# A change to a kernel

A Trainium2 kernel in raw Bass. Each change is traced through the code before it is run; then its result is given, and at the end why.

## The inputs

From the reference program:

~~~python
D_MODEL = 1024
BATCH = 1
SEQ = 512
DEPTH = 2
N_GROUPS = 4
GROUP_WIDTH = D_MODEL // N_GROUPS
D_MIX = N_GROUPS * GROUP_WIDTH
HEAD_DIM = 64
N_HEADS_G = GROUP_WIDTH // HEAD_DIM
RWKV_LORA = 32
RWKV_DECAY_SCALE = math.exp(-0.5)
RWKV_LNX_EPS = 64e-5
RWKV_IN = 3 * GROUP_WIDTH + 2 * RWKV_LORA
RWKV_COLS = RWKV_IN + GROUP_WIDTH
BRANCH_COLS = 4 * GROUP_WIDTH
W_IN_COLS = RWKV_COLS + 3 * BRANCH_COLS
CONV_WIDTH = 3
MOBA_BLOCK = 256
MOBA_TOPK = 3
MOBA_QBLOCK = 128
RET_CHUNK = 128
REL_BUCKETS = 32
REL_MAX_DIST = 128
NORM_EPS = 1e-6
kernel_name = "hymba_style_rwkv7_conv_moba_retnet_hybrid"
_drawn_inputs = setup_inputs
def setup_inputs(seed: int = 0) -> dict:
    key = jax.random.key(seed)
    ks = jax.random.split(key, 17)
    f32 = jnp.float32
    nrm = lambda k, shape: jax.random.normal(k, shape, f32)
    G, L = GROUP_WIDTH, RWKV_LORA
    return {
        "x": nrm(ks[0], (BATCH, SEQ, D_MODEL)),
        "norm_w": 1.0 + 0.02 * nrm(ks[1], (DEPTH, D_MODEL)),
        "w_in": nrm(ks[2], (DEPTH, D_MODEL, W_IN_COLS)) * D_MODEL ** -0.5,
        "w_out": nrm(ks[3], (DEPTH, D_MIX, D_MODEL)) * D_MIX ** -0.5,
        "rwkv_mu": jax.random.uniform(ks[4], (DEPTH, RWKV_IN), f32),
        "rwkv_w0": 0.5 * nrm(ks[5], (DEPTH, G)),
        "rwkv_w2": nrm(ks[6], (DEPTH, L, G)) * 0.5 * L ** -0.5,
        "rwkv_a0": 0.5 * nrm(ks[7], (DEPTH, G)),
        "rwkv_a2": nrm(ks[8], (DEPTH, L, G)) * 0.5 * L ** -0.5,
        "rwkv_k_k": 0.85 + 0.05 * nrm(ks[9], (DEPTH, G)),
        "rwkv_k_a": 1.0 + 0.05 * nrm(ks[10], (DEPTH, G)),
        "rwkv_r_k": 0.1 * nrm(ks[11], (DEPTH, N_HEADS_G, HEAD_DIM)),
        "rwkv_lnx_w": 1.0 + 0.02 * nrm(ks[12], (DEPTH, G)),
        "rwkv_lnx_b": 0.02 * nrm(ks[13], (DEPTH, G)),
        "conv_w": nrm(ks[14], (DEPTH, CONV_WIDTH, G)) * CONV_WIDTH ** -0.5,
        "rel_bias": 0.5 * nrm(ks[15], (REL_BUCKETS, N_HEADS_G)),
        "final_norm_w": 1.0 + 0.02 * nrm(ks[16], (D_MODEL,)),
    }
def setup_inputs(seed=0):
    import zlib
    import numpy as np
    out = dict(_drawn_inputs(seed))
    spreads = {}
    factors = {'rwkv_k_k': 8.0,
     'rwkv_lnx_w': 6.953,
     'rwkv_lnx_b': 6.882,
     'final_norm_w': 8.165,
     'rel_bias': 3.522}
    for name, (base, spread) in spreads.items():
        noise = np.random.default_rng([zlib.crc32(name.encode()), seed]).standard_normal(out[name].shape)
        drawn = base * np.exp(spread * noise) if base else spread * noise
        out[name] = __import__('jax').numpy.asarray(drawn.astype(out[name].dtype))
    for name, factor in factors.items():
        out[name] = (out[name] * factor).astype(out[name].dtype)
    return out
~~~

## The kernel

This version passes the check below. Parts that the changes do not touch are left out, as marked.

~~~python
import math
from contextlib import ExitStack
import numpy as np
import concourse.bass as bass
from concourse import mybir
F32 = mybir.dt.float32
F32R = mybir.dt.float32r
I32 = mybir.dt.int32
U8 = mybir.dt.uint8
ALU = mybir.AluOpType
ACT = mybir.ActivationFunctionType
AX_X = mybir.AxisListType.X
P = 128
DEPTH = 2
T = 512
D = 1024
G = 256
HEADS = 4
N = 64
NT = T // P
KT = D // P
CH = 64
NCH = T // CH
MATS = NT * HEADS
# ... lines 25 to 31 left out
LEVELS = [16, 32]
RAW, HI, LO = 3, 3, 3
DIST = T + P
RWKV, CONV, MOBA, RET = 0, 1088, 2112, 3136
TILE_COLS = {"wa": 768, "rwkv_g0": 832, "rwkv_g1": 960}
for _base, _names in ((RWKV, ("r", "k", "v")), (CONV, ("cb", "cc", "ch", "conv_g")),
                      (MOBA, ("mq", "mk", "mv", "moba_g")), (RET, ("rq", "rk", "rv", "ret_g"))):
    for _i, _n in enumerate(_names):
        for _p in range(2):
            TILE_COLS[f"{_n}{_p}"] = _base + G * _i + P * _p
TILES = ["k0", "k1", "wa", "r0", "r1", "v0", "v1", "rwkv_g0", "rwkv_g1",
# ... lines 43 to 48 stand in the diff
N_ROWS, N_PAR = 27, 35
MU_ROW = {"r0": 0, "r1": 1, "k0": 2, "k1": 3, "v0": 4, "v1": 5, "wa": 6}
MUC, HW0, HA0, KA2, KA1 = 0, 7, 9, 11, 13
N_DER = 15
CONSTS = [("ident", 128), ("eps", 2), ("one", 1), ("head_mean", 128), ("all_mean", 1), ("rot", 128), ("causal", 128),
          ("score_mask", 320), ("eye64", 64), ("k_decay", 16),
          ("chunk_reset", 512), ("cos", 512), ("sin", 512)]
COL, _at = {}, 0
for _n, _w in CONSTS:
# ... lines 58 to 64 stand in the diff
          ("kk_norm",), ("lora_tanh",), ("shift", "r1"), ("lora",), ("shift", "v0"), ("decay_scan",), ("shift", "v1"),
          ("decay_exp",), ("gate", "rwkv", 0), ("factors",), ("gate", "rwkv", 1)]
    s += [("copy", "rq0"), ("copy", "rq1"), ("bonus",), ("rotate", "rq0"), ("to_rows", "v"), ("copy", "rk0"), ("rotate", "rq1"),
          ("to_rows", "kap"), ("copy", "rk1"), ("rotate", "rk0"), ("to_rows", "bet"), ("copy", "rv0"), ("rotate", "rk1"),
          ("to_rows", "alp"), ("copy", "rv1"), ("scores", 0), ("scores", 1), ("to_rows", "rv"), ("gate", "ret", 0),
          ("scores", 2), ("scores", 3), ("gate", "ret", 1)]
    halves = []
    for kind, job in [("copy", j) for j in ("mq0", "mq1", "mk0", "mk1", "mv0", "mv1")] + [(("gate", "moba", 0), 0), (("gate", "moba", 1), 0)] \
            + [(("conv_c", 0), 0), (("conv_c", 1), 0), (("conv_h", 0), 0), (("conv_h", 1), 0), (("conv_b", 0), 0), (("conv_b", 1), 0),
               (("gate", "conv", 0), 0), (("gate", "conv", 1), 0)]:
# ... lines 75 to 102 stand in the diff
    s += [("split_y", k) for k in Y_ORDER[2:6]] + [("conv_out",)] + [("split_y", k) for k in Y_ORDER[6:]] + [("project_out", m) for m in range(KT)]
    return s
def project_name(step):
    kind = step[0]
    if kind == "gate":
        return f"{step[1]}_g{step[2]}"
    if kind in ("conv_c", "conv_h", "conv_b"):
        return {"conv_c": "cc", "conv_h": "ch", "conv_b": "cb"}[kind] + str(step[1])
    return step[1]
Y_ORDER = [6, 7, 4, 5, 0, 1, 2, 3]
STEPS = layer_steps()
def bank_jobs():
    pro = [("norm_cols", 7, 1)] + [(f"x_in{m}", m, 1) for m in range(KT)] + [("params0", 3, 1), ("params1", 4, 1)]
    layer = []
# ... lines 117 to 125 left out
    for step in STEPS:
        kind = step[0]
# ... lines 128 to 152 left out
        elif kind == "scores":
            for p in range(2):
                for hh in range(2):
                    any6(f"scores{step[1]}{p}{hh}")
# ... lines 157 to 166 stand in the diff
            g = step[1]
            if g == 2 or g == 10:
                layer.append((f"moba_y{g // 10}", 4, 1))
# ... lines 170 to 173 left out
        elif kind == "chunk_b":
            layer += [("b0", 5, 1), ("b1", 6, 1)]
        elif kind == "chunk_uw":
            layer += [(f"uw{t}", (7, 5, 6, 7)[t], 1) for t in range(NT)]
# ... lines 178 to 188 stand in the diff
            layer += [("y20", 5, 1), ("y21", 6, 1)]
        elif kind == "retain":
            i = step[1]
# ... lines 192 to 207 left out
def trunk_kernel(nc, x, norm_w, w_in, w_out, rwkv_mu, rwkv_w0, rwkv_w2, rwkv_a0, rwkv_a2, rwkv_k_k,
# ... lines 209 to 231 left out
    with ExitStack() as ctx:
# ... lines 233 to 236 left out
        act_hi = sb("act_hi", [P, KT, T], F32R)
        act_lo = sb("act_lo", [P, KT, T], F32R)
# ... lines 239 to 241 left out
        PG = 1040
# ... lines 243 to 246 left out
        par = sb("params", [P, DEPTH, N_PAR])
# ... lines 248 to 261 left out
        R, K, V, TH, TA, KN, PI = (pair(i) for i in (0, 1, 2, 3, 4, 5, 7))
# ... lines 263 to 268 left out
        rows = {n: page(i).rearrange("p (t c) -> p t c", t=NT)
                for n, i in (("bet", 13), ("kap", 14), ("v", 15), ("mv", 2), ("rv", 23))}
        SC = pages[:, 16 * PG:16 * PG + MATS * 320].rearrange("p (m c) -> p m c", m=MATS)
        MQ, MK = pair(4), pair(7)
        Ti, TiT, Xm = (page(i).rearrange("p (m c) -> p m c", m=MATS) for i in (3, 5, 6))
# ... lines 274 to 286 left out
        GT, HP, ST = (page(i).rearrange("p (a c i) -> p a c i", a=2, c=NCH) for i in (5, 3, 6))
        RSB, PB, PT = pair(1), pair(1), pair(10)
        Y1 = pair(24)
        CU = pages[:, 23 * PG:24 * PG].rearrange("p (a t) -> p a t", a=2)
        CA = pair(12)
        LNS, RY, RSQ = pair(11), pair(8), pair(24)
        sem = {}
        def s(name):
            if name not in sem:
                sem[name] = ctx.enter_context(nc.semaphore(name))
            return sem[name]
# ... lines 298 to 307 left out
        def at(name, layer, n=None):
            return s(name), layer * SIGNALS[name] + (SIGNALS[name] if n is None else n)
        def full(job, layer):
            b, nf, _, _ = locate(job, layer)
            return bank_full[b], nf + 1
        def read(job, layer, n=None):
            b, _, nr, readers = locate(job, layer)
            return bank_read[b], nr + (readers if n is None else n)
        def ps(job, layer):
            return bank[locate(job, layer)[0]]
        def done(job, layer):
            return bank_read[locate(job, layer)[0]]
# ... lines 320 to 324 left out
        def _(sp):
# ... lines 326 to 436 left out
        def _(pool):
# ... lines 438 to 448 left out
            for i in range(DEPTH * n_stream):
# ... lines 450 to 452 left out
                if i >= HI:
                    before = divmod(i - HI, n_stream)
# ... lines 455 to 459 left out
                if i >= LO:
                    before = divmod(i - LO, n_stream)
# ... lines 462 to 468 left out
        def _(pe):
            mm = pe.matmul
            def begin(job, layer):
                b, nf, nr, _ = locate(job, layer)
                if nr > 0:
                    pe.wait_ge(bank_read[b], nr)
                return bank[b]
            def end(ins, job, layer):
                ins.then_inc(bank_full[locate(job, layer)[0]], 1)
# ... lines 478 to 504 left out
            for layer in range(DEPTH):
                begun = set()
                def product(job, n):
                    i = layer * len(STREAM) + STREAM.index(job)
                    if n == 0:
# ... lines 510 to 523 stand in the diff
                    begun.add(job)
                    for n in range(KT // 2):
                        product(job, n)
                def second_half(job):
# ... lines 528 to 554 left out
                def gate(group, p):
# ... lines 556 to 580 left out
                def to_rows(what):
                    src = {"v": V, "kap": PI, "bet": TA, "alp": AR[:, 0], "mv": MVRAW, "rv": MVRAW}[what]
                    for p in range(2):
                        if what in ("mv", "rv"):
                            pe.wait_ge(*read(f"{what}{p}", layer))
                        elif what == "v":
                            pe.wait_ge(*read(f"v{p}", layer))
                        else:
                            pe.wait_ge(*at({"kap": "kappa", "bet": "beta", "alp": "alpha"}[what], layer))
# ... lines 590 to 593 left out
                def scores(t):
                    if t == 0:
                        pe.wait_ge(*at("rho", layer))
                    for p in range(2):
                        for hh in range(2):
# ... lines 599 to 607 left out
                            end(ins, job, layer)
                def inverse_x(n):
                    for g in range(2):
                        if n == LEVELS[0]:
# ... lines 612 to 641 stand in the diff
                    end(mm(b[:, :], const("rot"), RRAW[:, int(job[-1]), :], start=True, stop=True), f"rot_{job}", layer)
                def attend(g):
                    if 2 <= g:
# ... lines 645 to 655 left out
                    if 1 <= g <= 16:
                        pe.wait_ge(*at("prob_norm", layer, g))
# ... lines 658 to 680 left out
                def chunk_uw():
                    for q in range(2):
                        pe.wait_ge(*read(f"rows_alp{q}", layer))
                        pe.wait_ge(*read(f"b{q}", layer))
                        pe.wait_ge(*read(f"yt{LEVELS[-1]}_{q}", layer))
                    for t in range(NT):
# ... lines 687 to 691 left out
                        end(ins, f"uw{t}", layer)
                def chunk_g():
                    for t in range(NT):
                        pe.wait_ge(*read(f"uw{t}", layer))
# ... lines 696 to 732 stand in the diff
                            pe.wait_ge(*read(j, layer))
                        pe.wait_ge(*at("first_state", layer))
                    else:
                        pe.wait_ge(*read(f"chain{c - 1}", layer))
# ... lines 737 to 742 left out
                def chunk_y():
                    pe.wait_ge(*read(f"chain{NCH - 2}", layer))
# ... lines 745 to 753 left out
                def retain(i):
                    if i == 0:
                        pe.wait_ge(*at("rotated", layer))
# ... lines 757 to 770 left out
                def ln_mean():
# ... lines 772 to 775 left out
                def ln_var():
                    for p in range(2):
                        pe.wait_ge(*at("ln_sq", layer, p + 1))
                        b = begin(f"var{p}", layer)
                        end(mm(b[:, :], head_mean, LNS[:, p, :], start=True, stop=True), f"var{p}", layer)
                def ret_stat():
                    for p in range(2):
                        pe.wait_ge(*at("ret_sq", layer, p + 1))
                        b = begin(f"ret_ms{p}", layer)
                        end(mm(b[:, :], head_mean, RSQ[:, p, :], start=True, stop=True), f"ret_ms{p}", layer)
                def project_out(m):
                    project(f"out{m}")
                    for n in (m - 1, m) if m == KT - 1 else (m - 1,) if m > 0 else ():
                        if layer == DEPTH - 1:
                            row(n)
# ... lines 791 to 797 stand in the diff
                for name, *args in STEPS:
                    if name in run:
                        run[name](*args)
        @block.scalar
        def _(act):
            go = act.activation
# ... lines 804 to 808 left out
            for t in range(NT):
                act.wait_ge(s(f"x_loaded{t}"), 16)
                go(page(12), page(17 + t), ACT.Square, scale=D ** -0.5, accum_out=mean_sq[:, t:t + 1]).then_inc(s("x_mean"), 1)
                act.wait_ge(s("x_mean"), t + 1)
            go(root, mean_sq, ACT.Sqrt, bias=const("eps")[:, 0:1]).then_inc(s("root"), 1)
            for m in range(1, KT, 2):
                act.wait_ge(*full(f"x_in{m}", -1))
                go(XY[:, m, :], ps(f"x_in{m}", -1)[:, :], ACT.Copy).then_inc(done(f"x_in{m}", -1), 1)
            def square_x(layer, m):
# ... lines 818 to 820 left out
                go(half(24, m % 2), XY[:, m, :], ACT.Square).then_inc(s("x_sq"), 1)
            for layer in range(DEPTH + 1):
                if layer > 0:
                    act.wait_ge(*full("stat", layer - 1))
                    go(root, ps("stat", layer - 1)[:, 0:NT], ACT.Sqrt, bias=const("eps")[:, 0:1]).then_inc(done("stat", layer - 1), 1)
# ... lines 826 to 870 left out
                def gate(group, p):
# ... lines 872 to 891 left out
                def to_rows(what):
# ... lines 893 to 907 left out
                def inverse_x(n):
                    for g in range(2):
                        act.wait_ge(*full(f"x{n}_{g}", layer))
                        if n > LEVELS[0]:
                            act.wait_ge(*full(f"yt{n // 2}_{g}", layer))
                        go(Xm[:, 8 * g:8 * g + 8, :], ps(f"x{n}_{g}", layer)[:, :].rearrange("p (m c) -> p m c", m=8), ACT.Copy)\
                            .then_inc(done(f"x{n}_{g}", layer), 1)
                def attend(g):
                    if 1 <= g <= 16:
                        w = ((g - 1) % NT + 1) * P
                        act.wait_ge(*full(f"pt{g - 1}", layer))
                        go(PT[:, g % 2, 0:w], ps(f"pt{g - 1}", layer)[:, 0:w], ACT.Copy).then_inc(done(f"pt{g - 1}", layer), 1)
                    if g <= 15:
                        pb = PB[:, g % 2, 0:(g % NT + 1) * P]
                        act.wait_ge(*at("logit_max", layer, g + 1))
                        go(pb, pb, ACT.Exp, bias=small[:, g % 2:g % 2 + 1], accum_out=small[:, 2 + g % 2:3 + g % 2]).then_inc(s("prob"), 1)
                def conv_c(p):
# ... lines 925 to 927 left out
                    go(CU[:, p, 2:T + 2], ps(f"cc{p}", layer)[:, :], ACT.Copy).then_inc(done(f"cc{p}", layer), 1)
# ... lines 929 to 933 left out
                def chunk_uw():
                    for t in range(NT):
                        act.wait_ge(*full(f"uw{t}", layer))
# ... lines 937 to 950 stand in the diff
                    for u in (2 * i, 2 * i + 1) if i < 8 else ():
                        w = T - u % NT * P
                        if w > P:
# ... lines 954 to 956 left out
                def retain_out(p):
                    act.wait_ge(*full(f"ret_y{p}", layer))
                    go(RSQ[:, p, :], ps(f"ret_y{p}", layer)[:, :], ACT.Square).then_inc(s("ret_sq"), 1)
                    go(RY[:, p, :], ps(f"ret_y{p}", layer)[:, :], ACT.Copy).then_inc(done(f"ret_y{p}", layer), 1)
                def ln_square():
                    for p in range(2):
                        act.wait_ge(*read(f"mean{p}", layer))
                        go(LNS[:, p, :], Y1[:, p, :], ACT.Square).then_inc(s("ln_sq"), 1)
                def ln_var():
                    for p in range(2):
                        act.wait_ge(*full(f"var{p}", layer))
                        go(LNS[:, p, :], ps(f"var{p}", layer)[:, :], ACT.Sqrt, bias=const("eps")[:, 1:2]).then_inc(done(f"var{p}", layer), 1)
                def ret_root():
                    for p in range(2):
# ... lines 971 to 978 stand in the diff
                        act.wait_ge(*at({0: "y_rwkv", 1: "y_conv", 3: "y_ret"}[k // 2], layer, k % 2 + 1))
                    go(act_hi[:, k, :], XY[:, k, :], ACT.Copy).then_inc(s("y_hi"), 1)
                def project_out(m):
# ... lines 982 to 984 left out
                run = dict(norm=norm, shift=shift, kk_square=kk_square, kk_norm=kk_norm, lora_tanh=lora_tanh, lora=lora,
                           decay_exp=decay_exp, gate=gate, copy=copy, to_rows=to_rows,
                           inverse_x=inverse_x, attend=attend, conv_c=conv_c, chunk_b=chunk_b,
                           chunk_uw=chunk_uw, chunk_y1=chunk_y1, retain=retain, retain_out=retain_out,
                           ln_square=ln_square, ln_var=ln_var, ret_root=ret_root, split_y=split_y, project_out=project_out)
# ... lines 990 to 993 left out
        def _(dve):
            tt, ts, stt = dve.tensor_tensor, dve.tensor_scalar, dve.scalar_tensor_tensor
            n_step = [0]
            def mark(ins):
                n_step[0] += 1
                ins.then_inc(s("dve_step"), 1)
                return n_step[0]
            def link(ins):
                dve.wait_ge(s("dve_step"), mark(ins))
# ... lines 1003 to 1019 left out
            for layer in range(DEPTH + 1):
# ... lines 1021 to 1104 left out
                def bonus():
                    for p in range(2):
                        dve.wait_ge(*full(f"bonus{p}", layer))
                        stt(R[:, p, :], ps(f"bonus{p}", layer)[:, :], 64.0, V[:, p, :], ALU.mult, ALU.mult).then_inc(done(f"bonus{p}", layer), 1)
                def gate(group, p):
# ... lines 1110 to 1112 left out
                    stt(XY[:, k, :], XY[:, k, :], 1.0, ps(job, layer)[:, :], ALU.add, ALU.mult).then_inc(done(job, layer), 1)
                def scores(t):
                    for p in range(2):
                        for hh in range(2):
                            job = f"scores{t}{p}{hh}"
                            dve.wait_ge(*full(job, layer))
                            tt(SC[:, t * HEADS + 2 * p + hh, :], ps(job, layer)[:, 0:320], const("score_mask"), ALU.mult).then_inc(done(job, layer), 1)
                def mask(level, transposed, n):
                    return lmask[:, transposed, LEVELS.index(level), :].unsqueeze(1).to_broadcast([P, n, CH])
                def block_rows(part):
# ... lines 1123 to 1127 left out
                    for i in range(*((1, 8), (8, 12), (12, BLK))[part]):
                        prod = AT_prod[:, 0:i, 0:i]
                        link(tt(prod, T_blk[:, 0:i, 0:i].rearrange("p j k -> p k j"), A_blk[:, i:i + 1, 0:i].to_broadcast([P, i, i]), ALU.mult))
                        link(dve.tensor_reduce(T_blk[:, i, 0:i], prod, AX_X, ALU.add))
                    if part == 2:
                        dve.tensor_copy(TT_blk, T_blk.rearrange("p i j -> p j i")).then_inc(s("blocks_done"), 1)
# ... lines 1134 to 1143 stand in the diff
                def rotate(job):
                    p = int(job[-1])
                    j = ["rq0", "rq1", "rk0", "rk1"].index(job)
# ... lines 1147 to 1153 left out
                    tt(raw, ps(f"rot_{job}", layer)[:, :], const("sin"), ALU.mult).then_inc(done(f"rot_{job}", layer), 1)
                    dve.wait_ge(*read(f"rot_{job}", layer))
                    tt(dst, dst, raw, ALU.add).then_inc(s("rotated"), 1)
                def attend(g):
                    if g > 15:
                        return
                    h, _, _, qb = unit(g)
# ... lines 1161 to 1165 left out
                    stt(pb, ps(f"s{g}", layer)[:, 0:w], 0.125, bias[:, h, T - w:T], ALU.mult, ALU.add).then_inc(done(f"s{g}", layer), 1)
                    dve.wait_ge(*read(f"s{g}", layer))
                    dve.tensor_reduce(small[:, g % 2:g % 2 + 1], pb, AX_X, ALU.max, negate=True).then_inc(s("logit_max"), 1)
                    dve.wait_ge(*at("prob", layer, g + 1))
# ... lines 1170 to 1175 left out
                def finish_tile(k, y):
                    return stt(XY[:, k, :], y, 0.5, XY[:, k, :], ALU.mult, ALU.mult)
# ... lines 1178 to 1181 left out
                def conv_h(p):
                    dve.wait_ge(*full(f"ch{p}", layer))
                    dve.wait_ge(*read(f"cc{p}", layer))
                    tt(CU[:, p, 2:T + 2], CU[:, p, 2:T + 2], ps(f"ch{p}", layer)[:, :], ALU.mult).then_inc(done(f"ch{p}", layer), 1)
                    dve.wait_ge(*read(f"ch{p}", layer))
                    dve.wait_ge(*at("conv_pad", layer))
# ... lines 1188 to 1191 left out
                def conv_b(p):
                    dve.wait_ge(*full(f"cb{p}", layer))
                    tt(CA[:, p, :], CA[:, p, :], ps(f"cb{p}", layer)[:, :], ALU.mult).then_inc(done(f"cb{p}", layer), 1)
                def conv_out():
                    for p in range(2):
                        dve.wait_ge(*read(f"conv_g{p}", layer))
                        dve.wait_ge(*read(f"cb{p}", layer))
                        finish_tile(2 + p, CA[:, p, :]).then_inc(s("y_conv"), 1)
                par8 = lambda v, c: v.rearrange("p a (t x) i -> p a t x i", x=2)[:, :, :, c, :]
                chunk_ps = lambda j: ps(j, layer)[:, :].rearrange("p (a t i) -> p a t i", a=2, i=N)
                def chunk_g():
                    for c in range(2):
                        dve.wait_ge(*full(f"g{c}", layer))
# ... lines 1205 to 1220 stand in the diff
                        dve.wait_ge(*full(f"q{c}", layer))
                        for p in range(2):
                            ins = tt(rho[:, p, :, c, :], rho[:, p, :, c, :], chunk_ps(f"q{c}")[:, p], ALU.add)
                        ins.then_inc(done(f"q{c}", layer), 1)
                def chain(c):
                    dve.wait_ge(*full(f"chain{c}", layer))
# ... lines 1227 to 1229 left out
                    ins.then_inc(done(f"chain{c}", layer), 1)
                def chunk_y():
                    for c in range(2):
                        dve.wait_ge(*read(f"y1{c}", layer))
                    for p in range(2):
                        dve.wait_ge(*full(f"y2{p}", layer))
                        tt(Y1[:, p, CH:T], Y1[:, p, CH:T], ps(f"y2{p}", layer)[:, CH:T], ALU.add).then_inc(done(f"y2{p}", layer), 1)
# ... lines 1237 to 1241 left out
                def ln_mean():
                    for p in range(2):
                        dve.wait_ge(*full(f"mean{p}", layer))
                        tt(Y1[:, p, :], Y1[:, p, :], ps(f"mean{p}", layer)[:, :], ALU.subtract).then_inc(done(f"mean{p}", layer), 1)
                def ret_stat():
                    dve.wait_ge(s("ret_eps"), 16 * (layer + 1))
# ... lines 1248 to 1256 stand in the diff
                    dve.wait_ge(s("dve_step"), n_step[0])
# ... lines 1258 to 1276 stand in the diff
                def project_out(m):
                    dve.wait_ge(*full(f"out{m}", layer))
                    dve.wait_ge(s(f"x_back{m}"), 16 * (layer + 1))
                    tt(XY[:, m, :], XY[:, m, :], ps(f"out{m}", layer)[:, :], ALU.add).then_inc(done(f"out{m}", layer), 1)
                    if layer == DEPTH - 1:
# ... lines 1282 to 1288 stand in the diff
                           ln_recip=ln_recip, ln_scale=ln_scale, rwkv_finish=rwkv_finish, split_y=split_y,
                           project_out=project_out, decay_exp=pads)
                for name, *args in STEPS:
# ... lines 1292 to 1333 left out
def kernel(**inputs):
# ... lines 1335 to 1339 left out
    def give(name, a):
        a = _np.ascontiguousarray(a)
        arrays[f"in_{name}_dram"] = a
        args.append(nc.dram_tensor(f"in_{name}_dram", a.shape, mybir.dt.from_np(a.dtype), kind="ExternalInput").ap())
# ... lines 1344 to 1347 left out
    args.append(nc.dram_tensor("x_scratch", (KT, P, T), F32, kind="Internal").ap())
    args.append(nc.dram_tensor("bias_scratch", (HEADS, P, DIST + 1), F32, kind="Internal").ap())
    for n in ("a_scratch", "t_scratch", "tt_scratch"):
        args.append(nc.dram_tensor(n, (MATS, P, CH), F32, kind="Internal").ap())
    args.append(nc.dram_tensor("out_0_dram", (1, T, D), F32, kind="ExternalOutput").ap())
# ... lines 1353 to 1355 left out
~~~

## The check

Each version is built for the chip and then run in the instruction-level simulator with its race detector on. The run must end, and the outputs must be finite and agree with the reference within bounds. A version can fail by a data race, a semaphore race, a deadlock, NaN or inf, wrong values, a read of memory that it has not written, or a refusal by the build. The simulator fills memory that was never written with NaN and refuses most reads of bytes that still belong to an earlier tile. The race detector takes semaphore waits and drains, with what follows from them, as order. Queue order serves between TensorE's matmuls and transposes, except in the row-tile case below; on another engine it does not order a compute instruction's write after an earlier compute instruction's read, whatever the distance. It also counts as data races, when nothing orders them, two engines on one PSUM bank and 32-partition quadrant, reads included; two matmuls from different row tiles of one tiling mode into one bank and quadrant; and two Pool instructions in which different Q7 cores both read or both write the same 16 partitions, the cores being counted from each operand's start partition. A wait on an engine's compute instruction covers its earlier compute instructions. Most reads of SBUF or PSUM bytes last written under another tensor's name are refused, padding included.

## Change 1, to the kernel above

~~~diff
--- before.py
+++ after.py
@@ -43,6 +43,7 @@
          "rq0", "rq1", "rk0", "rk1", "rv0", "rv1", "ret_g0", "ret_g1",
          "mq0", "mq1", "mk0", "mk1", "mv0", "mv1", "moba_g0", "moba_g1",
          "cc0", "cc1", "ch0", "ch1", "cb0", "cb1", "conv_g0", "conv_g1"]
+LAST_TILE = TILES[-1]
 OUT_TILES = [f"out{m}" for m in range(KT)]
 STREAM = TILES + OUT_TILES
 MU, W0, A0, KKP, KAP, RKP, LNW, LNB, CONVW, NORMW = 0, 7, 9, 11, 13, 15, 17, 19, 21, 27
@@ -58,7 +59,6 @@
     COL[_n] = (_at, _at + _w)
     _at += _w
 N_CONST = _at
-INV0 = 5
 def layer_steps():
     s = [("norm",), ("k_pair",)]
     s += [("shift", "k0"), ("shift", "k1"), ("shift", "wa"), ("kk_square",), ("shift", "r0"),
@@ -75,28 +75,30 @@
         step = (kind, job) if kind == "copy" else kind
         halves += [("first_half", project_name(step)), step]
     between = [[] for _ in halves]
-    inverse = [(kind, n) for n in LEVELS for kind in ("inverse_x", "inverse_y")]
-    for i in range(3):
-        between[i].append(("block_rows", i))
-    for i, step in enumerate(inverse):
-        between[INV0 + i].append(step)
     for i in range(9):
         between[i].append(("retain", i))
-    between[4].append(("retain_out", 0))
-    between[8].append(("retain_out", 1))
-    between[9].append(("ret_stat",))
+    for i in range(3):
+        between[1 + i].append(("block_rows", i))
     between[3] += [("chunk_b",)]
-    between[10] += [("ret_root",), ("ret_recip", 0)]
-    between[11] += [("chunk_uw",), ("to_rows", "mv"), ("ret_recip", 1)]
-    after = {1: [("chunk_g",)], 2: [("chunk_h",)], 3: [("chunk_q",), ("chain", 1)], 4: [("chunk_y1",), ("chain", 2)], 5: [("chain", 3)],
-             6: [("chain", 4)], 7: [("chain", 5)], 8: [("chain", 6)], 9: [("chunk_y",)], 10: [("ln_mean",)], 11: [("ln_square",)],
-             12: [("ln_var",)], 13: [("ln_recip", 0)], 14: [("ln_recip", 1)], 15: [("ln_scale",)], 16: [("rwkv_finish",)], 17: []}
+    between[4] += [("retain_out", 0)]
+    for i, step in enumerate([("inverse_x", 16), ("inverse_y", 16), ("inverse_yt", 16), ("inverse_x", 32), ("inverse_yt", 32)]):
+        between[5 + i].insert(0, step)
+    between[8] += [("retain_out", 1)]
+    between[9] += [("ret_stat",)]
+    between[10] += [("chunk_uw",), ("ret_root",)]
+    between[11] += [("to_rows", "mv")]
+    before = {1: [("chunk_g",)], 2: [("chunk_h", 0)], 3: [("chunk_h", 1)], 4: [("chunk_q",), ("chain", 1)],
+              5: [("chunk_y1", 0), ("chain", 2)], 6: [("chunk_y1", 1), ("chain", 3)], 7: [("chain", 4)], 8: [("chain", 5)],
+              9: [("chain", 6)], 10: [("chunk_y",)], 11: [("ln_mean",)], 12: [("ln_var",)]}
+    after = {0: [("ret_recip", 0)], 1: [("ret_recip", 1)], 2: [("ret_recip", 2)], 3: [("ret_recip", 3), ("ret_finish",)],
+             11: [("ln_square",)], 12: [("ln_recip", 0)], 13: [("ln_recip", 1), ("ln_recip", 2)],
+             14: [("ln_recip", 3), ("ln_scale", 0)], 15: [("ln_scale", 1), ("rwkv_finish", 0)], 16: [("rwkv_finish", 1)]}
     for g in range(18):
-        between[11 + g] += after.get(g, [])
+        between[11 + g] += before.get(g, [])
         between[11 + g] += [("attend", g)]
         if g in (9, 17):
             between[11 + g].append(("attend_out", g // 10))
-    between[13].append(("ret_finish",))
+        between[11 + g] += after.get(g, [])
     for h, extra in zip(halves, between):
         s += [h] + extra
     s = s[:-1] + [("second_half", "conv_g1")] + [("split_y", k) for k in Y_ORDER[:2]] + [s[-1]]
@@ -157,10 +159,9 @@
         elif kind == "inverse_x":
             layer += [(f"x{step[1]}_0", 5, 1), (f"x{step[1]}_1", 6, 1)]
         elif kind == "inverse_y":
-            for g in range(2):
-                if step[1] != LEVELS[-1]:
-                    layer.append((f"y{step[1]}_{g}", 5 + g, 1))
-                layer.append((f"yt{step[1]}_{g}", 7, 1))
+            layer += [(f"y{step[1]}_0", 5, 1), (f"y{step[1]}_1", 6, 1)]
+        elif kind == "inverse_yt":
+            layer += [(f"yt{step[1]}_0", 7, 1), (f"yt{step[1]}_1", 5, 1)]
         elif kind == "rotate":
             any6(f"rot_{step[1]}")
         elif kind == "attend":
@@ -178,11 +179,11 @@
         elif kind == "chunk_g":
             layer += [("g0", 5, 1), ("g1", 6, 1)]
         elif kind == "chunk_h":
-            layer += [("h0", 7, 1), ("h1", 5, 1)]
+            layer.append((f"h{step[1]}", 7 - 2 * step[1], 1))
         elif kind == "chunk_q":
             layer += [("q0", 6, 1), ("q1", 7, 1)]
         elif kind == "chunk_y1":
-            layer += [("y10", 5, 1), ("y11", 6, 1)]
+            layer.append((f"y1{step[1]}", 5 + step[1], 1))
         elif kind == "chain":
             layer.append((f"chain{step[1]}", 7, 1))
         elif kind == "chunk_y":
@@ -510,14 +511,16 @@
                         pe.wait_ge(s("w_split"), i + 1)
                         begin(job, layer)
                     is_out = job in OUT_TILES
-                    k = Y_ORDER[n] if is_out else n
+                    k = Y_ORDER[n] if is_out or job == LAST_TILE else n
                     if job in ("k0", "out0"):
                         pe.wait_ge(*at("y_split" if is_out else "h_split", layer, n + 1))
                     b = ps(job, layer)
                     hi, lo = w_hi[:, i % HI, k, :], w_lo[:, i % LO, k, :]
                     mm(b[:, :], hi, act_hi[:, k, :], start=n == 0, stop=False)
-                    mm(b[:, :], hi, act_lo[:, k, :], start=False, stop=False)
-                    ins = mm(b[:, :], lo, act_hi[:, k, :], start=False, stop=n == KT - 1)
+                    mm(b[:, :], lo, act_hi[:, k, :], start=False, stop=False)
+                    ins = mm(b[:, :], hi, act_lo[:, k, :], start=False, stop=n == KT - 1)
+                    if job == LAST_TILE and n < KT - 1:
+                        ins.then_inc(s("h_used"), 1)
                     if n == KT - 1:
                         end(ins, job, layer)
                 def first_half(job):
@@ -612,30 +615,24 @@
                             pe.wait_ge(s("t_back"), 32 * (layer + 1))
                         else:
                             pe.wait_ge(*read(f"y{n // 2}_{g}", layer))
-                        b = begin(f"x{n}_{g}", layer)
-                        for i in range(8):
-                            for c in range(2):
-                                r = slice(64 * c, 64 * c + 64)
-                                ins = mm(b[r, i * CH:(i + 1) * CH], SC[r, 8 * g + i, 128:192], Ti[r, 8 * g + i, :], start=True, stop=True)
-                        end(ins, f"x{n}_{g}", layer)
+                        each_matrix(f"x{n}_{g}", SC[:, :, 128:192], Ti, g)
                 def inverse_y(n):
+                    for g in range(2):
+                        pe.wait_ge(*read(f"x{n}_{g}", layer))
+                        each_matrix(f"y{n}_{g}", TiT, Xm, g)
+                def inverse_yt(n):
                     for g in range(2):
                         pe.wait_ge(*read(f"x{n}_{g}", layer))
                         if n > LEVELS[0]:
                             pe.wait_ge(*read(f"yt{n // 2}_{g}", layer))
-                        if n != LEVELS[-1]:
-                            b = begin(f"y{n}_{g}", layer)
-                            for i in range(8):
-                                for c in range(2):
-                                    r = slice(64 * c, 64 * c + 64)
-                                    ins = mm(b[r, i * CH:(i + 1) * CH], TiT[r, 8 * g + i, :], Xm[r, 8 * g + i, :], start=True, stop=True)
-                            end(ins, f"y{n}_{g}", layer)
-                        b = begin(f"yt{n}_{g}", layer)
-                        for i in range(8):
-                            for c in range(2):
-                                r = slice(64 * c, 64 * c + 64)
-                                ins = mm(b[r, i * CH:(i + 1) * CH], Xm[r, 8 * g + i, :], TiT[r, 8 * g + i, :], start=True, stop=True)
-                        end(ins, f"yt{n}_{g}", layer)
+                        each_matrix(f"yt{n}_{g}", Xm, TiT, g)
+                def each_matrix(job, lhs, rhs, g):
+                    b = begin(job, layer)
+                    for i in range(8):
+                        for c in range(2):
+                            r = slice(64 * c, 64 * c + 64)
+                            ins = mm(b[r, i * CH:(i + 1) * CH], lhs[r, 8 * g + i, :], rhs[r, 8 * g + i, :], start=True, stop=True)
+                    end(ins, job, layer)
                 def rotate(job):
                     pe.wait_ge(*read(job, layer))
                     b = begin(f"rot_{job}", layer)
@@ -696,37 +693,38 @@
                     for q in range(2):
                         pe.wait_ge(*read(f"rows_bet{q}", layer))
                         pe.wait_ge(*read(f"rows_kap{q}", layer))
-                    by_chunk("g")
-                def chunk_h():
-                    by_chunk("h")
+                    by_chunk("g", 0)
+                    by_chunk("g", 1)
+                def chunk_h(c):
+                    by_chunk("h", c)
                 def chunk_q():
-                    by_chunk("q")
-                def chunk_y1():
-                    by_chunk("y")
-                def by_chunk(what):
+                    by_chunk("q", 0)
+                    by_chunk("q", 1)
+                def chunk_y1(c):
+                    by_chunk("y", c)
+                def by_chunk(what, c):
                     U, W = UW[:, :, 0, :], UW[:, :, 1, :]
-                    for c in range(2):
-                        job = f"{what}{c}" if what != "y" else f"y1{c}"
-                        b = begin(job, layer)
-                        r = slice(64 * c, 64 * c + 64)
-                        for p in range(2):
-                            for t in range(NT):
-                                for hh in range(2):
-                                    h = 2 * p + hh
-                                    m = t * HEADS + h
-                                    o = b[64 * hh:64 * hh + 64, (p * NT + t) * CH:(p * NT + t + 1) * CH]
-                                    bet, kap, v = (rows[x][r, t, h * N:(h + 1) * N] for x in ("bet", "kap", "v"))
-                                    if what == "g":
-                                        ins = mm(o, W[r, m, :], bet, start=True, stop=True)
-                                    elif what == "q":
-                                        ins = mm(o, W[r, m, :], SC[r, m, 192:256], start=True, stop=True)
-                                    elif what == "h":
-                                        mm(o, kap, v, start=True, stop=False)
-                                        ins = mm(o, bet, U[r, m, :], start=False, stop=True)
-                                    else:
-                                        mm(o, v, SC[r, m, 64:128], start=True, stop=False)
-                                        ins = mm(o, U[r, m, :], SC[r, m, 192:256], start=False, stop=True)
-                        end(ins, job, layer)
+                    job = f"{what}{c}" if what != "y" else f"y1{c}"
+                    b = begin(job, layer)
+                    r = slice(64 * c, 64 * c + 64)
+                    for p in range(2):
+                        for t in range(NT):
+                            for hh in range(2):
+                                h = 2 * p + hh
+                                m = t * HEADS + h
+                                o = b[64 * hh:64 * hh + 64, (p * NT + t) * CH:(p * NT + t + 1) * CH]
+                                bet, kap, v = (rows[x][r, t, h * N:(h + 1) * N] for x in ("bet", "kap", "v"))
+                                if what == "g":
+                                    ins = mm(o, W[r, m, :], bet, start=True, stop=True)
+                                elif what == "q":
+                                    ins = mm(o, W[r, m, :], SC[r, m, 192:256], start=True, stop=True)
+                                elif what == "h":
+                                    mm(o, kap, v, start=True, stop=False)
+                                    ins = mm(o, bet, U[r, m, :], start=False, stop=True)
+                                else:
+                                    mm(o, v, SC[r, m, 64:128], start=True, stop=False)
+                                    ins = mm(o, U[r, m, :], SC[r, m, 192:256], start=False, stop=True)
+                    end(ins, job, layer)
                 def chain(c):
                     if c == 1:
                         for j in ("g0", "g1"):
@@ -791,7 +789,7 @@
                         stat(layer, n)
                 run = dict(norm=norm, k_pair=k_pair, first_half=first_half, second_half=second_half, shift=shift, copy=copy, gate=gate, conv_c=conv_c, conv_h=conv_h,
                            conv_b=conv_b, kk_square=kk_square, lora=lora, bonus=bonus, to_rows=to_rows, scores=scores,
-                           inverse_x=inverse_x, inverse_y=inverse_y, rotate=rotate, attend=attend,
+                           inverse_x=inverse_x, inverse_y=inverse_y, inverse_yt=inverse_yt, rotate=rotate, attend=attend,
                            chunk_b=chunk_b, chunk_uw=chunk_uw, chunk_g=chunk_g, chunk_h=chunk_h, chunk_q=chunk_q, chunk_y1=chunk_y1,
                            chain=chain, chunk_y=chunk_y, retain=retain,
                            ln_mean=ln_mean, ln_var=ln_var, ret_stat=ret_stat, project_out=project_out)
@@ -937,14 +935,14 @@
                         go(UW[:, t * HEADS:(t + 1) * HEADS, :, :],
                            ps(f"uw{t}", layer)[:, :].rearrange("p (m x i) -> p m x i", m=HEADS, x=2), ACT.Copy)\
                             .then_inc(done(f"uw{t}", layer), 1)
-                def chunk_y1():
-                    act.wait_ge(*at("y_ret", layer))
-                    for c in range(2):
-                        act.wait_ge(*full(f"y1{c}", layer))
-                        for p in range(2):
-                            ins = go(Y1[:, p, :].rearrange("p (t c i) -> p t c i", c=2, i=CH)[:, :, c, :],
-                                     ps(f"y1{c}", layer)[:, p * 256:(p + 1) * 256].rearrange("p (t i) -> p t i", i=CH), ACT.Copy)
-                        ins.then_inc(done(f"y1{c}", layer), 1)
+                def chunk_y1(c):
+                    if c == 0:
+                        act.wait_ge(*at("y_ret", layer))
+                    act.wait_ge(*full(f"y1{c}", layer))
+                    for p in range(2):
+                        ins = go(Y1[:, p, :].rearrange("p (t c i) -> p t c i", c=2, i=CH)[:, :, c, :],
+                                 ps(f"y1{c}", layer)[:, p * 256:(p + 1) * 256].rearrange("p (t i) -> p t i", i=CH), ACT.Copy)
+                    ins.then_inc(done(f"y1{c}", layer), 1)
                 def retain(i):
                     if layer == 0 and i == 0:
                         act.wait_ge(s("const_b"), 16 * 4)
@@ -971,8 +969,11 @@
                         act.wait_ge(*read(f"ret_ms{p}", layer))
                         go(RSQ[:, p, :], RSQ[:, p, :], ACT.Sqrt).then_inc(s("ret_root"), 1)
                 def split_y(k):
-                    if k == Y_ORDER[0]:
-                        act.wait_ge(*full("conv_g1", layer))
+                    n = Y_ORDER.index(k)
+                    if n < KT - 1:
+                        act.wait_ge(s("h_used"), layer * (KT - 1) + n + 1)
+                    else:
+                        act.wait_ge(*full(LAST_TILE, layer))
                     if k // 2 == 2:
                         act.wait_ge(*read(f"moba_y{k % 2}", layer))
                     else:
@@ -1134,10 +1135,12 @@
                 def inverse_y(n):
                     for g in range(2):
                         m8 = slice(8 * g, 8 * g + 8)
-                        if n != LEVELS[-1]:
-                            dve.wait_ge(*full(f"y{n}_{g}", layer))
-                            dve.copy_predicated(Ti[:, m8, :], mask(n, 0, 8), ps(f"y{n}_{g}", layer)[:, :].rearrange("p (m c) -> p m c", m=8))\
-                                .then_inc(done(f"y{n}_{g}", layer), 1)
+                        dve.wait_ge(*full(f"y{n}_{g}", layer))
+                        dve.copy_predicated(Ti[:, m8, :], mask(n, 0, 8), ps(f"y{n}_{g}", layer)[:, :].rearrange("p (m c) -> p m c", m=8))\
+                            .then_inc(done(f"y{n}_{g}", layer), 1)
+                def inverse_yt(n):
+                    for g in range(2):
+                        m8 = slice(8 * g, 8 * g + 8)
                         dve.wait_ge(*full(f"yt{n}_{g}", layer))
                         dve.copy_predicated(TiT[:, m8, :], mask(n, 1, 8), ps(f"yt{n}_{g}", layer)[:, :].rearrange("p (m c) -> p m c", m=8))\
                             .then_inc(done(f"yt{n}_{g}", layer), 1)
@@ -1205,16 +1208,16 @@
                         for p in range(2):
                             ins = tt(par8(GT, c)[:, p], chunk_ps(f"g{c}")[:, p], const("eye64").unsqueeze(1).to_broadcast([P, NT, N]), ALU.add)
                         ins.then_inc(done(f"g{c}", layer), 1)
-                def chunk_h():
+                def chunk_h(c):
                     we = w_end[:].rearrange("p a (t x) -> p a t x", x=2)
-                    for c in range(2):
-                        dve.wait_ge(*full(f"h{c}", layer))
-                        for p in range(2):
-                            ins = tt(par8(HP, c)[:, p], chunk_ps(f"h{c}")[:, p], we[:, p, :, c].unsqueeze(2).to_broadcast([P, NT, N]), ALU.mult)
-                        ins.then_inc(done(f"h{c}", layer), 1)
-                    for c in range(2):
-                        dve.wait_ge(*read(f"h{c}", layer))
-                    dve.tensor_copy(ST[:, :, 1, :], HP[:, :, 0, :]).then_inc(s("first_state"), 1)
+                    dve.wait_ge(*full(f"h{c}", layer))
+                    for p in range(2):
+                        ins = tt(par8(HP, c)[:, p], chunk_ps(f"h{c}")[:, p], we[:, p, :, c].unsqueeze(2).to_broadcast([P, NT, N]), ALU.mult)
+                    ins.then_inc(done(f"h{c}", layer), 1)
+                    if c == 1:
+                        for j in range(2):
+                            dve.wait_ge(*read(f"h{j}", layer))
+                        dve.tensor_copy(ST[:, :, 1, :], HP[:, :, 0, :]).then_inc(s("first_state"), 1)
                 def chunk_q():
                     rho = AR[:, 1].rearrange("p a (t x i) -> p a t x i", x=2, i=CH)
                     for c in range(2):
@@ -1248,9 +1251,11 @@
                     for p in range(2):
                         dve.wait_ge(*full(f"ret_ms{p}", layer))
                         tt(RSQ[:, p, :], ps(f"ret_ms{p}", layer)[:, :], eps_page[:, p * T:(p + 1) * T], ALU.add).then_inc(done(f"ret_ms{p}", layer), 1)
-                def ret_recip(p):
+                def ret_recip(i):
+                    p, a = divmod(i, 2)
                     dve.wait_ge(*at("ret_root", layer, p + 1))
-                    mark(dve.reciprocal(RSQ[:, p, :], RSQ[:, p, :]))
+                    v = RSQ[:, p, a * T // 2:(a + 1) * T // 2]
+                    mark(dve.reciprocal(v, v))
                 def ret_finish():
                     for p in range(2):
                         dve.wait_ge(*read(f"ret_y{p}", layer))
@@ -1258,19 +1263,20 @@
                     link(tt(RY, RY, RSQ, ALU.mult))
                     for p in range(2):
                         finish_tile(6 + p, RY[:, p, :]).then_inc(s("y_ret"), 1)
-                def ln_recip(p):
+                def ln_recip(i):
+                    p, a = divmod(i, 2)
                     dve.wait_ge(*read(f"var{p}", layer))
-                    mark(dve.reciprocal(LNS[:, p, :], LNS[:, p, :]))
-                def ln_scale():
+                    v = LNS[:, p, a * T // 2:(a + 1) * T // 2]
+                    mark(dve.reciprocal(v, v))
+                def ln_scale(p):
                     dve.wait_ge(s("dve_step"), n_step[0])
-                    link(tt(Y1, Y1, LNS, ALU.mult))
-                def rwkv_finish():
-                    for p in range(2):
-                        mark(ts(Y1[:, p, :], Y1[:, p, :], par[:, layer, LNW + p:LNW + p + 1], par[:, layer, LNB + p:LNB + p + 1], ALU.mult, ALU.add))
+                    y = Y1[:, p, :]
+                    link(tt(y, y, LNS[:, p, :], ALU.mult))
+                    mark(ts(y, y, par[:, layer, LNW + p:LNW + p + 1], par[:, layer, LNB + p:LNB + p + 1], ALU.mult, ALU.add))
+                def rwkv_finish(p):
                     dve.wait_ge(s("dve_step"), n_step[0])
-                    link(tt(Y1, Y1, R, ALU.add))
-                    for p in range(2):
-                        finish_tile(p, Y1[:, p, :]).then_inc(s("y_rwkv"), 1)
+                    link(tt(Y1[:, p, :], Y1[:, p, :], R[:, p, :], ALU.add))
+                    finish_tile(p, Y1[:, p, :]).then_inc(s("y_rwkv"), 1)
                 def split_y(k):
                     dve.wait_ge(*at("y_hi", layer, Y_ORDER.index(k) + 1))
                     tt(act_lo[:, k, :], XY[:, k, :], act_hi[:, k, :].bitcast(F32), ALU.subtract).then_inc(s("y_split"), 1)
@@ -1282,7 +1288,7 @@
                         for n in (m - 1, m) if m == KT - 1 else (m - 1,) if m > 0 else ():
                             evacuate_row(n)
                 run = dict(norm=norm, shift=shift, kk_norm=kk_norm, decay_scan=decay_scan, factors=factors, bonus=bonus,
-                           gate=gate, scores=scores, block_rows=block_rows, inverse_y=inverse_y, rotate=rotate,
+                           gate=gate, scores=scores, block_rows=block_rows, inverse_y=inverse_y, inverse_yt=inverse_yt, rotate=rotate,
                            attend=attend, attend_out=attend_out, conv_c=conv_c, conv_h=conv_h, conv_b=conv_b,
                            conv_out=conv_out, chunk_g=chunk_g, chunk_h=chunk_h, chunk_q=chunk_q, chain=chain, chunk_y=chunk_y,
                            retain=retain, ln_mean=ln_mean, ret_stat=ret_stat, ret_recip=ret_recip, ret_finish=ret_finish,
~~~

### Trace

1. Hunks in order.
 - `LAST_TILE = TILES[-1]`, which is "conv_g1". `INV0` goes.
 - `layer_steps`: `block_rows` moves to slots 1 to 3, the inverse to slots 5 to 9, `chunk_uw` to slot 10, and the chunk, ln and ret_recip steps are spread over slots 11 to 28.
 - `bank_jobs`: y on banks 5 and 6, yt on 7 and 5, with h and y1 listed one job at a time.
 - `product`: k order and matmul order for the last tile, plus semaphore `h_used`.
 - PE: `each_matrix`, `inverse_yt`, `by_chunk(what, c)`.
 - ACT: `chunk_y1(c)`, `split_y` waits.
 - DVE: `inverse_yt`, `chunk_h(c)`, halved reciprocals, per-p `ln_scale` and `rwkv_finish`.

2. Does `h_used` protect `act_hi` and `act_lo`? For conv_g1, n=0..7 gives k=6,7,4,5,0,1,2,3. Weights and activations use the same k, so the sum keeps all its terms. `start=n == 0` is on the first matmul and `stop=n == KT - 1` on the last.
 - The increment sits on `mm(b[:, :], hi, act_lo[:, k, :], ...)`, third of its k, so both halves of that k have been read. There are 7 increments a layer, at n=0..6.
 - ACT's `split_y(6)` in layer 0 waits for 1; k=3 (n=7) waits on `full(LAST_TILE, layer)`. In layer 1, k=6 waits for 8 and k=2 (n=6) for 14, equal to 2*7.
 - A matmul increment fires at completion, and the Trainium skill's TensorE page states that matmuls complete in program order, so earlier tiles' reads of `act_hi` are covered too.
 - conv_g0's second half is in half 29 and conv_g1's first half is half 30. DVE writes `act_lo` only after `y_hi`, which follows that wait. One engine does all the increments, so the waits are unambiguous. n=7 alone uses `end`, so no matmul carries two increments.

3. Can `split_y` block? PE runs `second_half conv_g1` before the first two split steps, and that product waits on no y tile. `split_y` of 6 and 7 also needs `y_ret`, finished in slot 14. No cycle appears.

4. Inverse order: x16 slot 5, y16 slot 6, yt16 slot 7, x32 slot 8, yt32 slot 9.
 - Could ACT overwrite `Xm` at x32 while y16 or yt16 reads it? ACT waits `full(f"yt{n // 2}_{g}")`, and y16 precedes yt16 on PE, so both readers are finished.
 - Does x32 see the new `Ti`? PE waits `read(f"y{n // 2}_{g}")`. yt32 reads `TiT` after `read(f"yt{n // 2}_{g}")`.
 - DVE overwrites `TiT[:, m8]` after full yt16_g, by which time y16's reads of `TiT` are over. y32 is neither listed nor issued, so the counts agree.

5. Banks 5, 6 and 7 through the inverse: x16 5,6; y16 5,6; yt16 7,5; x32 5,6; yt32 7,5; uw 7,5,6,7. `begin` waits for every previous read count on the bank, and the list is built from the same STEPS. PE's in-step order y_0,y_1 and yt_0,yt_1 matches. x32_0 on bank 5 waits for yt16_1's DVE read, an earlier step. Within one job the two row tiles write partitions 0-63 and 64-127, hence different quadrants, so they do not collide.

6. `chunk_uw` in slot 10 waits yt32 reads from slot 9 and b from slot 3. PE's g waits read uw, so GT on page 5 is written after the last use of `TiT`. HP on page 3 and ST on page 6 come later than the final reads of `Ti` and `Xm`. These aliases stay ordered.

7. h0 is in slot 13 on bank 7, h1 in slot 14 on bank 7-2=5, q in slot 15 on 6 and 7, then chain1 on 7. `first_state` is raised in `chunk_h(1)`, after both h reads, before PE's `chain(1)` in slot 15 needs it. chain6 is in slot 20, `chunk_y` in slot 21, whose wait is `chain{NCH - 2}` = chain6. y10 is on bank 5 in slot 16, y11 on 6 in slot 17, y20 and y21 in slot 21: each behind an earlier read.

8. Page 24 is RSQ and then Y1. `ret_recip` 0..3 in slots 11 to 14 covers columns 0:256 and 256:512 of p=0 and p=1 (`a * T // 2`). `ret_finish` follows in slot 14, and its `dve.wait_ge(s("dve_step"), n_step[0])` covers all four. ACT's `chunk_y1(0)` in slot 16 waits for full `y_ret`, two increments. `chunk_y1(1)` has no such wait, but ACT has already passed it, and that wait closes the question.

9. LayerNorm. Mean is in slot 22 before `attend` 11 and the square after it; var is before `attend` 12.
 - Reciprocals 0; 1,2; 3 are in slots 23, 24 and 25. i=0,1 waits `read var0` and i=2,3 `read var1`.
 - `ln_scale(0)` waits for the whole `dve_step` count, then links its multiply before the `ts`. `rwkv_finish(0)` in slot 26 waits for the count again, covering that `ts`; its add is linked before `finish_tile`. p=1 repeats this in slots 26 and 27.
 - `y_rwkv` still rises twice, p=0 first, as `split_y` expects.

10. `chunk_y` passes from slot 20 to slot 21, and half 21 is `conv_h 0`. DVE now writes CA, page 12, before PE reads the rho part of `AR` for y2. Is `AR` on page 12? Its definition is left out. The printed views on page 12 are CA and the prologue scratch. CA's own write follows `full(ch0)`, which covers all earlier PE reads, chunk_uw's among them. No printed line gives a conflict.

11. `block_rows` in slots 1 to 3 gives `blocks_done` before PE waits `t_back` in slot 5, and DVE needs only earlier PE steps to reach it. The operands of the halved reciprocals are SBUF to SBUF and start at partition 0. Every renamed step is in its engine's `run`, with matching arguments on PE, ACT and DVE.

12. Weighing: no printed path races or cycles. The riskiest new access is ACT overwriting `act_hi` while conv_g1 is still running, closed by `act.wait_ge(s("h_used"), layer * (KT - 1) + n + 1)`. What remains is the unseen placement of `AR` against CA. The forecast is that the version passes.

Verdict before the run: it passes the check (chance of passing: 83 in 100).

### Result

The version passed the check.

## Why change 1 passed

A near version deadlocked:

~~~text
DeadlockException: Deadlock detected!
simulate(): machine quiescent with 19 timeline(s) still parked — deadlock:
  core 0 I-175: parked on SemWait { wait: SyncWait { sync_type: semaphore, id: 129, ant_name: Some("w_split"), wait_mode: sem_ge_imm, wait_value: Some(26), wait_reg: None }, receive_overhead_ns: 0 }
  core 0 I-2348: parked on SemWait { wait: SyncWait { sync_type: semaphore, id: 108, ant_name: Some("bank0_read"), wait_mode: sem_ge_imm, wait_value: Some(19), wait_reg: None }, receive_overhead_ns: 12 }
[cut]
~~~

From that version to this one:

~~~diff
--- before.py
+++ after.py
@@ -86,5 +86,6 @@
     between[8] += [("retain_out", 1)]
     between[9] += [("ret_stat",)]
-    between[10] += [("chunk_uw",), ("to_rows", "mv"), ("ret_root",)]
+    between[10] += [("chunk_uw",), ("ret_root",)]
+    between[11] += [("to_rows", "mv")]
     before = {1: [("chunk_g",)], 2: [("chunk_h", 0)], 3: [("chunk_h", 1)], 4: [("chunk_q",), ("chain", 1)],
               5: [("chunk_y1", 0), ("chain", 2)], 6: [("chunk_y1", 1), ("chain", 3)], 7: [("chain", 4)], 8: [("chain", 5)],
~~~

It holds because `between[11] += [("to_rows", "mv")]` places that step late enough. Each projection job adds a `first_half` entry and then its own step. Jobs count mq0 0, mq1 1, mk0 2, mk1 3, mv0 4, mv1 5, so mv1's first half is half 10 and `("copy", "mv1")` is half 11. PE's `to_rows` runs `pe.wait_ge(*read(f"{what}{p}", layer))` for mv0 and mv1. That read needs mv1's finished product, whose second half belongs to the copy step (body left out).

The near version had `to_rows` in `between[10]`, before half 11. PE then waits on a product that it issues only later in its own queue.

The message fits. From `TILES`, mv1 is stream index 22 and cc0 is 25. A wait for `w_split` 26 means that tile 25 was not split. With `HI` and `LO` at 3, that split looks back to tile 22, mv1, whose second half was never issued. The `bank0_read` wait for 19 is likely PE's read wait for mv1; the message does not name the job.

The rule comes from the code: an engine runs STEPS in order, so a wait for a product that the same engine issues must come after that issue. The kernel before the change also had `to_rows` in slot 11.

On a chip. No chip run of this version is shown, and a pass in the simulator leaves that open.

The trace in hindsight. The forecast was right, but no step decided it on the line that mattered: `("to_rows", "mv")` was never placed against `copy mv1`. Step 1 leaves it out of its list. Step 12 names the overwrite of `act_hi` as the riskiest access; the `h_used` counts in step 2 (1, 8, 14) recount correctly, but the near failure lay elsewhere.

False: step 1, "spread over slots 11 to 28"; the last such step, `("rwkv_finish", 1)`, is in slot 11+16=27, and slot 28 adds only attend steps. Also false: step 1, "k order and matmul order for the last tile"; only the k order depends on `job == LAST_TILE`, while the second and third matmuls of `product` are swapped for every tile. The swap only reorders terms of the same sum.

Step 10 rested on the left-out definition of `AR`; the pass settles that doubt for the simulator. Steps 3 to 9 recount correctly, and step 11's pairing of steps with `run` holds.

To carry over. When steps are redistributed among halves of a software-pipelined list, check for each moved step that the half issuing the product it waits on comes earlier in the same engine's order, here `copy mv1` before `to_rows mv`.
